# A change to a kernel

A Trainium2 kernel in Tile for eight cores. Each change is traced through the code before it is run; then its result is given, and at the end why.

## The inputs

From the reference program:

~~~python
D_MODEL = 1024
BATCH = 1
SEQ = 1024
DEPTH = 1
PLE_DIM = 256
CONV_HEADS = 8
CONV_HEAD_DIM = 64
CONV_WIDTH = CONV_HEADS * CONV_HEAD_DIM
CONV_K = 3
MLA_HEADS = 8
Q_LORA = 256
KV_LORA = 128
QK_NOPE = 64
QK_ROPE = 32
V_HEAD = 64
MLA_WIDTH = MLA_HEADS * V_HEAD
D_MIX = CONV_WIDTH + MLA_WIDTH
D_IN = 3 * CONV_WIDTH + Q_LORA + KV_LORA + QK_ROPE
D_FF = 2816
FFN_CONV_K = 3
Q_BLOCK = 128
ROPE_THETA = 10000.0
EPS = 1e-6
kernel_name = "hybrid_shortconv_mla_convffn_ple"
_first_inputs = setup_float32
_narrow_inputs = setup_float32
~~~

The reference program's inputs, by name, type and shape, before any split over the cores:

~~~text
x: bfloat16 [1, 1024, 1024]
p: bfloat16 [1, 1, 1024, 256]
norm_mix_g: bfloat16 [1, 1024]
w_in: bfloat16 [1, 1024, 1952]
conv_w: bfloat16 [1, 3, 512]
q_norm_g: bfloat16 [1, 256]
w_uq: bfloat16 [1, 256, 768]
kv_norm_g: bfloat16 [1, 128]
w_ukv: bfloat16 [1, 128, 1024]
w_o: bfloat16 [1, 1024, 1024]
norm_ffn_g: bfloat16 [1, 1024]
w_up: bfloat16 [1, 1024, 5632]
ffn_conv_w: bfloat16 [1, 3, 5632]
ffn_conv_b: bfloat16 [1, 5632]
w_down: bfloat16 [1, 2816, 1024]
ple_norm_g: bfloat16 [1, 1024]
w_ple_gate: bfloat16 [1, 1024, 1024]
w_ple_proj: bfloat16 [1, 256, 1024]
final_norm_g: bfloat16 [1024]
~~~

## The kernel

This version passes the check below. Parts that the changes do not touch are left out, as marked.

~~~python
import ml_dtypes
import numpy as np
import concourse.bass as bass
import concourse.tile as tile
from concourse import mybir
from concourse.libnrt import CoreAddress, get_dma_mask_from_physical, logical_to_physical_core_id
BF = mybir.dt.bfloat16
F32 = mybir.dt.float32
ALU = mybir.AluOpType
ACTF = mybir.ActivationFunctionType
AX = mybir.AxisListType
G8 = [list(range(8))]
D = 1024
T = 128
NH = 8
EPS = 1e-6
DFF = 2816
PW = DFF // 4
FW = 384
def input_shard_spec():
    sh = ("core_a", "core_b", "hbm")
    return {"p": (None, None, sh, None)}
def kernel(tc, ins, outs):
    nc = tc.nc
    out = outs[0]
    pid = nc.partition_id()
    E = mybir.EngineType
    par = pid % 2
# ... lines 29 to 47 left out
    with ExitStack() as es:
# ... lines 49 to 51 left out
        def after(i, j):
            tc.add_manual_dep(i.ins, j.ins.name, mybir.DependencyInfo(mybir.DependencyClass.Sync, mybir.DependencyReason.DATA),
                              reason="keep the DMA engines free for the exchange")
        nc.scalar.preload_act_table(ACTF.Exp)
        ident = cst.tile([128, 128], BF, name="ident")
        nc.scalar.dma_start(out=ident[:], in_=id_d[:, :])
        rows = cst.tile([8, 128], BF, name="rows")
        nc.scalar.dma_start(out=rows[0:8, :], in_=ins["norm_mix_g"][0].rearrange("(a b) -> a b", b=128))
        XH = act.tile([2, D], BF, name="XH", tag="fct", bufs=4)
        nc.scalar.dma_start(out=XH[0:1, :], in_=x[0, bass.ds((pid * T + 1023) % 1024, 1), :])
        nc.scalar.dma_start(out=XH[1:2, :], in_=x[0, bass.ds((pid * T + 128) % 1024, 1), :])
        wlat = wts.tile([128, 8, 416], BF, name="wlat")
        nc.sync.dma_start(out=wlat[:, 0:4, :], in_=w_in[:, 0:4, 1536:1952])
        X = act.tile([128, D], BF, name="X")
        nc.sync.dma_start(out=X[:], in_=x[0, bass.ds(pid * T, T), :])
        nc.sync.dma_start(out=wlat[:, 4:8, :], in_=w_in[:, 4:8, 1536:1952])
        wukv = wts.tile([128, 1024], BF, name="wukv")
        nc.sync.dma_start(out=wukv[:], in_=ins["w_ukv"][0])
        rows1 = cst.tile([16, 128], BF, name="rows1")
        tb = cst.tile([128, 64], F32, name="tb")
        nc.sync.dma_start(out=tb[:], in_=tbl_d[bass.ds(pid * T, T), :])
        wuq = wts.tile([128, 2, 768], BF, name="wuq")
# ... lines 74 to 77 left out
        hmk = cst.tile([128, 2], F32, name="hmk")
        late = []
        def big(nm):
            return wts.tile([128, 2048], BF, tag="big", bufs=16, name=nm)
        rows2 = cst.tile([16, 128], BF, name="rows2")
        frow = cst.tile([4, 2 * FW], BF, name="frow")
        emk = cst.tile([128, 2], F32, name="emk")
        P_t = act.tile([128, 256], BF, name="P_t")
# ... lines 86 to 94 left out
        def small():
            if smalls:
                o, i_ = smalls.pop(0)
                late.append(nc.sync.dma_start(out=o, in_=i_))
# ... lines 99 to 122 left out
        wup = wts.tile([128, 8, 2 * FW], BF, name="wup")
        w_up = ins["w_up"][0].rearrange("(kt k) n -> k kt n", k=128)
        for gu in range(2):
            late.append(nc.sync.dma_start(out=wup[:, :, 128 + 256 * gu:384 + 256 * gu], in_=w_up[:, :, bass.ds(win + gu * DFF + 64, 256)]))
        wpp = wts.tile([128, 2, D], BF, name="wpp")
        late.append(nc.sync.dma_start(out=wpp[:], in_=ins["w_ple_proj"][0].rearrange("(kt k) n -> k kt n", k=128)))
        wg = []
        late2, late3, late4, late5 = [], [], [], []
        w_gt = ins["w_ple_gate"][0].rearrange("(kt k) n -> k kt n", k=128)
        def w_gate(a, b):
            for i in range(a, b):
                v = big(f"wg{i}")[:].rearrange("k (kt n) -> k kt n", kt=2)
                (late, late, late4, late5)[i].append(nc.sync.dma_start(out=v, in_=w_gt[:, i * 2:(i + 1) * 2, :]))
                wg.extend([v[:, 0, :], v[:, 1, :]])
# ... lines 137 to 162 left out
        gfin = wts.tile([128, D], BF, name="gfin")
        late5.append(nc.sync.dma_start(out=gfin[:], in_=ins["final_norm_g"].rearrange("(o n) -> o n", o=1).broadcast_to([128, D])))
        mhalf = cst.tile([128, 2], F32, name="mhalf")
        nc.gpsimd.memset(mhalf[:], -0.5)
        def rstd_of(ms, n=128, nm="", add=None):
            r = act.tile([n, 1], F32, name="rstd" + nm)
            if add is not None:
                me = act.tile([n, 1], F32, name="mse" + nm)
                nc.gpsimd.tensor_scalar(out=me[:], in0=ms, scalar1=add, scalar2=None, op0=ALU.add)
                ms = me[:]
            nc.gpsimd.tensor_tensor(out=r[:], in0=ms, in1=mhalf[0:n, 0:1], op=ALU.pow)
            return r
        junk = act.tile([128, D], BF, name="junk")
        KH = [(0, 2), (2, 4), (4, 8)]
        kTh = [act.tile([98, 8, b - a, T], BF, name=f"kT{a}") for a, b in KH]
        kOf = [(i, h - a) for i, (a, b) in enumerate(KH) for h in range(a, b)]
        vA = act.tile([128, 8, 520], BF, name="vA")
        qT = act.tile([98, 8, T], BF, name="qT")
        yT = act.tile([128, 8, T], BF, name="yT")
        x2 = act.tile([128, D], F32, name="x2")
        wtmp = cst.tile([128, 1], F32, name="wtmp")
        pj = act.tile([128, D], F32, name="pj")
        ALL = {E.PE, E.DVE, E.Activation}
        SC = 96.0 ** -0.5
        zz = act.tile([128, 512], BF, name="zz", tag="pt", bufs=4)
        nc.gpsimd.memset(zz[:], 0.0)
        ones = act.tile([128, 128], F32, name="ones")
        nc.gpsimd.memset(ones[:], 1.0)
        kO = act.tile([98, 8, T], BF, name="kO", tag="kO")
        nc.gpsimd.memset(kO[96:98, :, :], 1.0)
        vO = act.tile([128, 8, 65], BF, name="vO")
        nc.gpsimd.memset(vO[:, :, 64:65], 1.0)
        kvs = ExitStack()
        cc = kvs.enter_context(tc.collective(replica_groups=G8, shared_outs=[k[:] for k in kTh] + [vA[:]], sems=4))
        wu8 = wukv[:].rearrange("l (h c) -> l h c", h=8)
        wq8 = wuq[:].rearrange("l k (h c) -> l k h c", h=8)
        with tc.psum_pool(name="ps1", bufs=1) as ps, tc.manual_schedule(engines=ALL | {E.Pool}):
            def tpose(dst, src, n=128):
                nc.tensor.transpose(dst, src, ident[0:n, 0:n])
            gv = cst.tile([128, 40], F32, name="gv")
            fcw = cst.tile([128, 6, 4], F32, name="fcw")
            vp = ps.tile([128, 40], BF, name="vp", tag="tp", bufs=2)
            lp = ps.tile([128, 512], F32, name="mm", bufs=5)
            cv0 = ps.tile([128, 3, 130], F32, name="cv")
            def spin(n, w=390):
                for _ in range(n):
                    nc.tensor.matmul(cv0[:].rearrange("a b c -> a (b c)")[:, 0:w], zz[:, 0:128], zz[:, 0:w], start=True, stop=True)
            spin(8)
            tpose(vp[:, 0:8], rows[0:8, :], 8)
            hT = act.tile([128, 8, 128], BF, name="hT", tag="H")
            hTn = act.tile([128, 8, 130], BF, name="hTn")
            hpA = ps.tile([128, 5, 128], BF, name="tp", bufs=2)
            hpB = ps.tile([128, 3, 128], BF, name="tp", bufs=2)
            ms = act.tile([128, 2], F32, name="ms")
# ... lines 217 to 220 left out
            msx = act.tile([128, 1], F32, name="msx")
# ... lines 222 to 230 left out
            def rstd_lat(m, nm):
                me = act.tile([128, 1], F32, name="mse" + nm)
                nc.gpsimd.tensor_scalar(out=me[:], in0=msx[:], scalar1=EPS, scalar2=m, op0=ALU.mult, op1=ALU.add)
                return rstd_of(me[:], nm=nm)
# ... lines 235 to 237 left out
            dgx = act.tile([128, 128], F32, name="dgx")
            nc.scalar.activation(dgx[:], ident[:], ACTF.Copy, scale=rs[:])
            lq = ps.tile([128, 512], F32, name="mm", bufs=5)
            for kt in range(8):
                nc.tensor.matmul(lq[:, 0:256], hT[:, kt, :], wlat[:, kt, 0:256], start=kt == 0, stop=kt == 7)
            rbp = ps.tile([128, 128], F32, name="mm", bufs=5)
            nc.tensor.matmul(rbp[:], ones[:], dgx[:], start=True, stop=True)
            rb = act.tile([128, 128], F32, name="rb")
            mk = act.tile([128, 1], F32, name="mk")
            nc.scalar.activation(junk[:, 0:128], lp[:, 256:384], ACTF.Square, scale=128.0 ** -0.5, accum_out=mk[:])
            rk = rstd_lat(mk[:], "k")
            mq = act.tile([128, 1], F32, name="mq")
# ... lines 250 to 252 left out
            vp = ps.tile([128, 40], BF, name="vp", tag="tp", bufs=2)
            tpose(vp[:, 0:15], rows1[0:15, :], 15)
            nc.scalar.copy(gv[:, 8:23], vp[:, 0:15])
            hhp = ps.tile([128, 8, 2], BF, name="hhp", tag="tp", bufs=2)
            for kt in range(8):
                tpose(hhp[:, kt, :], XH[:, kt * 128:(kt + 1) * 128], 2)
            tbr = cst.tile([128, 64], F32, name="tbr")
            nc.vector.tensor_scalar(out=tbr[:], in0=tb[:], scalar1=rs[:], scalar2=None, op0=ALU.mult)
            def rope(dst, src, h, nm, tb=tb):
                t1 = act.tile([128, h, 32], F32, name="rt1" + nm, tag="fct" if h == 8 else "rt1", bufs=4 if h == 8 else 1)
                t2 = act.tile([128, h, 32], F32, name="rt2" + nm, tag="fct" if h == 8 else "rt2", bufs=4 if h == 8 else 1)
                nc.vector.tensor_tensor(out=t1[:], in0=src, in1=tb[:, 0:32].unsqueeze(1).broadcast_to([128, h, 32]), op=ALU.mult)
                nc.vector.tensor_tensor(out=t2[:, :, 0:16], in0=src[:, :, 16:32],
                                        in1=tb[:, 32:48].unsqueeze(1).broadcast_to([128, h, 16]), op=ALU.mult)
                nc.vector.tensor_tensor(out=t2[:, :, 16:32], in0=src[:, :, 0:16],
                                        in1=tb[:, 48:64].unsqueeze(1).broadcast_to([128, h, 16]), op=ALU.mult)
                nc.vector.tensor_tensor(out=dst, in0=t1[:], in1=t2[:], op=ALU.add)
            krt = act.tile([128, 1, 32], BF, name="krt")
            rope(krt[:], lp[:, 384:416].rearrange("a (h b) -> a h b", h=1), 1, "k", tbr)
            spin(2)
            def hTn_(eng, a, b):
                eng.tensor_tensor(out=hTn[:, a:b, 1:129], in0=hT[:, a:b, :],
                                  in1=rb[:].unsqueeze(1).broadcast_to([128, b - a, 128]), op=ALU.mult)
            cN = act.tile([128, 128], BF, name="cN")
            nc.vector.tensor_scalar(out=cN[:], in0=lp[:, 256:384], scalar1=rk[:], scalar2=None, op0=ALU.mult)
            hsq = act.tile([128, 8, 2], F32, name="hsq")
            hht = act.tile([128, 8, 2], F32, name="hht")
            nc.vector.tensor_copy(hht[:], hhp[:])
            nc.vector.tensor_tensor(out=hsq[:], in0=hht[:], in1=hht[:], op=ALU.mult)
            nc.vector.tensor_tensor(out=hht[:], in0=hht[:], in1=gv[:, 0:8].unsqueeze(2).broadcast_to([128, 8, 2]), op=ALU.mult)
            cp = ps.tile([128, 128], BF, name="tp", bufs=2)
            tpose(cp[:], cN[:])
            ssp = ps.tile([128, 8, 2], F32, name="ssp", tag="tp", bufs=2)
            nc.tensor.matmul(ssp[:], ones[:], hsq[:], start=True, stop=True)
            hTn_(nc.vector, 0, 3)
            qN = act.tile([128, 256], BF, name="qN")
            nc.vector.tensor_scalar(out=qN[:], in0=lq[:, 0:256], scalar1=rq[:], scalar2=None, op0=ALU.mult)
            msh = act.tile([128, 2], F32, name="msh")
            nc.vector.tensor_reduce(out=msh[:], in_=ssp[:].rearrange("p k h -> p h k"), axis=AX.X, op=ALU.add)
            hTn_(nc.gpsimd, 5, 8)
            def conv_mm(j, i, dst):
                for kt in range(8):
                    nc.tensor.matmul(dst, wcv[j // 2][i][:, kt, (j % 2) * 128:(j % 2 + 1) * 128], hTn[:, kt, :], start=kt == 0, stop=kt == 7)
            xss = {}
            def conv_sb(j, ct, a=0, b=3):
                if a == 0:
                    xss[j] = act.tile([128, 3, 130], F32, name="xs", bufs=2)
                nc.scalar.copy(xss[j][:, a:b, :], ct)
            def conv_ops(j):
                xs = xss[j]
                u = act.tile([128, 130], F32, name="u", bufs=2)
                t = act.tile([128, 128], F32, name="cvt", bufs=2)
                t2 = [act.tile([128, 128], F32, name="cvt2", bufs=2) for _ in range(2)]
                def tap(k, dst):
                    return lambda: nc.gpsimd.tensor_scalar(out=dst[:], in0=u[:, k:k + 128], scalar1=gv[:, 11 + 4 * k + j:12 + 4 * k + j],
                                                           scalar2=None, op0=ALU.mult)
                def add(k):
                    return lambda: nc.gpsimd.tensor_tensor(out=t[:], in0=t[:], in1=t2[k][:], op=ALU.add)
                return [lambda: nc.gpsimd.tensor_tensor(out=u[:], in0=xs[:, 0, :], in1=xs[:, 1, :], op=ALU.mult),
                        tap(0, t), tap(1, t2[0]), tap(2, t2[1]), add(0), add(1),
                        lambda: nc.gpsimd.tensor_tensor(out=yT[:, j, :], in0=xs[:, 2, 1:129], in1=t[:], op=ALU.mult)]
            def conv_dve(j):
                xs = xss[j]
                u = act.tile([128, 130], F32, name="u", bufs=2)
                nc.vector.tensor_tensor(out=u[:], in0=xs[:, 0, :], in1=xs[:, 1, :], op=ALU.mult)
                t = act.tile([128, 128], F32, name="cvt", bufs=2)
                nc.vector.tensor_scalar(out=t[:], in0=u[:, 0:128], scalar1=gv[:, 11 + j:12 + j], scalar2=None, op0=ALU.mult)
                for k in (1, 2):
                    nc.vector.scalar_tensor_tensor(out=t[:], in0=u[:, k:k + 128], scalar=gv[:, 11 + 4 * k + j:12 + 4 * k + j], in1=t[:],
                                                   op0=ALU.mult, op1=ALU.add)
                nc.vector.tensor_tensor(out=yT[:, j, :], in0=xs[:, 2, 1:129], in1=t[:], op=ALU.mult)
            def ksend(i):
                a, b = KH[i]
                return cc.remote_dma_broadcast_einops(
                    kTh[i][:].rearrange("d r h t -> d r (h t)"), kO[:, a:b, :].rearrange("d h t -> d (h t)"),
                    remote_sem=cc.sems[i], repeat="R p f -> S p R f")
            kps = []
            for h0, h1 in ((0, 2), (2, 4)):
                kp = ps.tile([96, h1 - h0, 128], F32, name="mm", bufs=5)
                nc.tensor.matmul(kp[64:96], krt[:, 0, :], ident[:].unsqueeze(1).broadcast_to([128, h1 - h0, 128]), start=True, stop=True)
                kps.append(kp)
            cT = act.tile([128, 128], BF, name="cT")
            nc.scalar.activation(cT[:], cp[:], ACTF.Copy, scale=gv[:, 8:9])
            qp = ps.tile([128, 2, 128], BF, name="tp", bufs=2)
            qnT = act.tile([128, 2, 128], BF, name="qnT")
            for k in range(2):
                tpose(qp[:, k, :], qN[:, k * 128:(k + 1) * 128])
            nc.vector.tensor_tensor(out=qnT[:], in0=qp[:], in1=gv[:, 9:11].unsqueeze(2).broadcast_to([128, 2, 128]), op=ALU.mult)
            for i, h0 in enumerate((0, 2)):
                for h in (h0, h0 + 1):
                    nc.tensor.matmul(kps[i][0:64, h - h0, :], wu8[:, h, 0:64], cT[:], start=True, stop=True)
            nc.scalar.copy(kO[0:96, 0:2, :], kps[0][:])
            inc = [ksend(0)]
            nc.scalar.copy(kO[0:96, 2:4, :], kps[1][:])
            inc.append(ksend(1))
            rh = act.tile([128, 2], F32, name="rh")
            nc.gpsimd.tensor_scalar(out=rh[:], in0=msh[:], scalar1=1.0 / D, scalar2=EPS, op0=ALU.mult, op1=ALU.add)
            nc.gpsimd.tensor_tensor(out=rh[:], in0=rh[:], in1=mhalf[:], op=ALU.pow)
            nc.gpsimd.tensor_tensor(out=rh[:], in0=rh[:], in1=hmk[:], op=ALU.mult)
            hTn_(nc.vector, 3, 5)
            rp = ps.tile([128, 8, 32], F32, name="mm", bufs=5)
            for k in range(2):
                nc.tensor.matmul(rp[:], qnT[:, k, :], wq8[:, k, :, 64:96], start=k == 0, stop=k == 1)
            k4 = ps.tile([96, 4, 128], F32, name="mm", bufs=5)
            nc.tensor.matmul(k4[64:96], krt[:, 0, :], ident[:].unsqueeze(1).broadcast_to([128, 4, 128]), start=True, stop=True)
            for h in range(4, 8):
                nc.tensor.matmul(k4[0:64, h - 4, :], wu8[:, h, 0:64], cT[:], start=True, stop=True)
            vp2 = ps.tile([128, 512], F32, name="mm", bufs=5)
            nc.tensor.matmul(vp2[:], cT[:], wu8[:, :, 64:128], start=True, stop=True)
            nc.scalar.copy(kO[0:96, 4:8, :], k4[:])
            nc.scalar.copy(vO[:, :, 0:64], vp2[:].rearrange("t (h c) -> t h c", h=8))
            inc.append(ksend(2))
            trig = cc.last_trigger
            qrt = act.tile([128, 8, 32], BF, name="qrt")
            rope(qrt[:], rp[:], 8, "q")
            nc.vector.tensor_tensor(out=hTn[:, :, 0:130:129], in0=hht[:], in1=rh[:].unsqueeze(1).broadcast_to([128, 8, 2]), op=ALU.mult)
            qps = [ps.tile([96, 2, 128], F32, name="mm", bufs=5) for _ in range(4)]
            for h in range(8):
                for k in range(2):
                    nc.tensor.matmul(qps[h // 2][0:64, h % 2, :], wq8[:, k, h, 0:64], qnT[:, k, :], start=k == 0, stop=k == 1)
            for h in range(8):
                nc.tensor.matmul(qps[h // 2][64:96, h % 2, :], qrt[:, h, :], ident[:], start=True, stop=True)
            for i in range(4):
                (nc.vector.tensor_copy if i % 2 == 0 else nc.scalar.copy)(qT[0:96, 2 * i:2 * i + 2, :], qps[i][:])
            with kvs:
                incv = cc.remote_dma_broadcast_einops(vA[:], vO[:].rearrange("t h c -> t (h c)"),
                                                      remote_sem=cc.sems[3], repeat="R p f -> S p R f")
                for dm in late:
                    after(dm, trig)
                for i, n, dst in ((0, inc[0], kTh[0][:]), (1, inc[1], kTh[1][:]), (2, inc[2], kTh[2][:]), (3, incv, vA[:])):
                    cc.wait_inc(cc.sems[i], n, acquire=[dst])
        yM = act.tile([128, 8, 64], BF, name="yM")
        x1 = act.tile([128, D], F32, name="x1")
        x1b = act.tile([128, D], BF, name="H")
        m1 = act.tile([128, 4], F32, name="m1")
        hfO = act.tile([128, 8, T], BF, name="hfO", tag="kO")
        hfT = act.tile([128, 64 * T], BF, name="hfT")
        HC = [(0, 1), (1, 2), (2, 4), (4, 6), (6, 8)]
        hfA = [hfT[:, a * 8 * T:b * 8 * T].rearrange("p (r k t) -> p r k t", r=8, k=b - a) for a, b in HC]
        hfk = [hfA[i][:, :, kt - a, :] for i, (a, b) in enumerate(HC) for kt in range(a, b)]
        hfs = ExitStack()
        with tc.psum_pool(name="ps2", bufs=1, reuse_waits="tile") as ps, tc.manual_schedule(engines=ALL | {E.Pool}):
            nms, s1t, m3s, pts, os_ = {}, {}, {}, {}, {}
            def S(i):
                h, n = i // 2, i % 2
                s1 = s1t[i] = ps.tile([128, 512], F32, name="s1", bufs=3)
                nc.tensor.matmul(s1[:], qT[0:96, h, :], kTh[kOf[h][0]][0:96, n * 4:(n + 1) * 4, kOf[h][1], :], start=True, stop=True)
            def R(i):
                b, c = i // 4, i % 4
                if c == 0:
                    nms[b] = act.tile([128, 2, 2], F32, name="nm", bufs=2)
                nc.vector.tensor_reduce(out=nms[b][:, c // 2, c % 2:c % 2 + 1], in_=s1t[i][:], axis=AX.X, op=ALU.max, negate=True)
            def M(b):
                m3 = m3s[b] = act.tile([128, 2, 2], BF, name="m3", bufs=2)
                mm = act.tile([128, 2], F32, name="mmn", bufs=2)
                for e in range(2):
                    nc.gpsimd.tensor_scalar(out=mm[:, e:e + 1], in0=nms[b][:, e, 0:1], scalar1=nms[b][:, e, 1:2], scalar2=None, op0=ALU.min)
                nc.gpsimd.tensor_copy(m3[:, :, 0], mm[:])
                nc.gpsimd.tensor_tensor(out=m3[:, :, 1], in0=mm[:], in1=m3[:, :, 0], op=ALU.subtract)
            def mp_(b):
                mp = ps.tile([2, 2, 128], BF, name="mp", bufs=1)
                for i in range(2):
                    nc.tensor.transpose(mp[:, i, :], m3s[b][:, i, :], ident[:])
                nc.scalar.copy(qT[96:98, b * 2:b * 2 + 2, :], mp[:])
            def s2_(h, n):
                s2 = ps.tile([128, 4, 128], F32, name="s2", bufs=2)
                for r in range(4):
                    nc.tensor.matmul(s2[:, r, :], kTh[kOf[h][0]][:, n * 4 + r, kOf[h][1], :], qT[:, h, :], start=True, stop=True)
                pt = pts[h, n] = act.tile([128, 4, 128], BF, name="pt", bufs=4)
                nc.scalar.activation(pt[:], s2[:], ACTF.Exp, scale=SC)
            def o_(h, n):
                b, i = h // 2, h % 2
                if i == 0 and n == 0:
                    os_[b] = ps.tile([128, 2, 65], F32, name="o", bufs=1)
                for r in range(4):
                    nc.tensor.matmul(os_[b][:, i, :], pts[h, n][:, r, :], vA[:, n * 4 + r, h * 65:(h + 1) * 65],
                                     start=n == 0 and r == 0, stop=n == 1 and r == 3)
            def N(b):
                o = os_[b]
                rz = act.tile([128, 2], F32, name="rz", bufs=2)
                nc.vector.reciprocal(rz[:], o[:, :, 64])
                nc.vector.tensor_tensor(out=yM[:, b * 2:b * 2 + 2, :], in0=o[:, :, 0:64],
                                        in1=rz[:].unsqueeze(2).broadcast_to([128, 2, 64]), op=ALU.mult)
            def y_(b):
                yp = ps.tile([128, 128], BF, name="yp", tag="mp", bufs=1)
                nc.tensor.transpose(yp[:], yM[:, 2 * b:2 * b + 2, :].rearrange("a b c -> a (b c)"), ident[:])
                nc.scalar.copy(yT[:, 4 + b, :], yp[:])
            def rows_T():
                vp = ps.tile([128, 40], BF, name="vp", tag="mp", bufs=1)
                nc.tensor.transpose(vp[:, 0:16], rows2[:], ident[0:16, 0:16])
                srcs = [frow[:, 128 + 256 * gu + 128 * i:256 + 256 * gu + 128 * i] for i in range(2) for gu in range(2)]
                srcs += [frow[:, bass.ds(par * 640, 128)], frow[:, bass.ds(640 - par * 640, 128)]]
                for i, src in enumerate(srcs):
                    nc.tensor.transpose(vp[:, 16 + i * 4:20 + i * 4], src, ident[0:4, 0:4])
                nc.scalar.copy(gv[:, 24:40], vp[:, 0:16])
                nc.scalar.copy(fcw[:].rearrange("p i k -> p (i k)"), vp[:, 16:40])
            op = []
            hx = slice(0, 512), slice(512, 768), slice(768, 1024)
            def x_():
                for n in range(3):
                    op.append(ps.tile([128, 512], F32, name="s1", bufs=3)[:, 0:hx[n].stop - hx[n].start])
                    nc.tensor.matmul(op[n], ident[:], X[:, hx[n]], start=True, stop=False)
            def w_(kt, last=False, ns=(0, 1, 2)):
                for n in ns:
                    nc.tensor.matmul(op[n], yT[:, kt, :], wo[kt][:, hx[n]], start=False, stop=last)
            cvt = {}
            def cv_(j, c, t=None, k=None):
                t = j if t is None else t
                k = c if k is None else k
                if k == 0:
                    cvt[t] = ps.tile([128, 3, 130], F32, name="cv", bufs=1)
                conv_mm(j, (0, 2, 1)[c], cvt[t][:, k, :])
            pq = []
            hfc = []
            def pump(n):
                for f in pq[:n]:
                    f()
                del pq[:n]
            def SR(i):
                S(i)
                if i % 4 == 3 and i > 8:
                    N(i // 4 - 2)
                R(i)
                if i % 4 == 3:
                    M(i // 4)
                    if i == 7:
                        hfc.append(hfs.enter_context(tc.collective(replica_groups=G8, shared_outs=[hfT[:]], sems=5)))
                    pump(4)
# ... lines 481 to 551 left out
            rows_T()
            nc.scalar.activation(wtmp[:], pts[7, 1][:, 0, 0:1], ACTF.Silu)
            for kt in (1, 4, 5, 2):
                w_(kt)
# ... lines 556 to 559 left out
            ms1 = act.tile([128, 1], F32, name="msf")
            def sq1(n):
                nc.scalar.activation(junk[:, hx[n]], op[n], ACTF.Square, scale=float(D) ** -0.5, accum_out=m1[:, n:n + 1])
            sq1(0)
            sq1(2)
            nc.vector.tensor_copy(x1b[:, hx[1]], op[1])
            sqj = act.tile([128, 256], F32, name="gt", tag="fct", bufs=4)
            nc.vector.tensor_tensor_reduce(out=sqj[:], in0=x1b[:, hx[1]], in1=x1b[:, hx[1]], scale=1.0 / D, scalar=EPS,
                                           op0=ALU.mult, op1=ALU.add, accum_out=m1[:, 1:2])
            nc.vector.tensor_scalar(out=ms1[:], in0=m1[:, 0:1], scalar1=m1[:, 1:2], scalar2=m1[:, 2:3], op0=ALU.add, op1=ALU.add)
            r1 = rstd_of(ms1[:], nm="f")
            nc.scalar.copy(x1b[:, hx[0]], op[0])
            nc.vector.tensor_copy(x1b[:, hx[2]], op[2])
            dg = act.tile([128, 128], BF, name="dg")
            nc.vector.tensor_scalar(out=dg[:], in0=ident[:], scalar1=r1[:], scalar2=None, op0=ALU.mult)
            for n in range(3):
                nc.scalar.copy(x1[:, hx[n]], op[n])
        with tc.psum_pool(name="ps3", bufs=1, reuse_waits="tile") as ps:
            pjp = [ps.tile([128, 512], F32, name="pj", bufs=2) for _ in range(2)]
            pp = ps.tile([128, 2, 128], BF, name="pp")
            spt = ps.tile([128, 256], F32, name="spin")
            with hfs:
                cc = hfc[0]
                incs = []
                def send(c):
                    incs.append(cc.remote_dma_broadcast_einops(
                        hfA[c].rearrange("p r a t -> p r (a t)"), hfO[:, HC[c][0]:HC[c][1], :].rearrange("p a t -> p (a t)"),
                        remote_sem=cc.sems[c], repeat="R p f -> S p R f"))
                    if c == 3:
                        for dm in late2:
                            after(dm, cc.last_trigger)
                wsp = wup[:, 0, :]
                with tc.manual_schedule(engines={E.PE, E.DVE, E.Activation}):
                    for _ in range(5):
                        nc.tensor.matmul(spt[:], wsp[:, 128:256], wsp[:, 128:384], start=True, stop=True)
                    for c, (a, b) in enumerate(HC):
                        hp = ps.tile([128, 2, 128], F32, name="tp", bufs=4)
                        for kt in range(a, b):
                            nc.tensor.matmul(hp[:, kt - a, :], x1b[:, kt * 128:(kt + 1) * 128], dg[:], start=True, stop=True)
                        if c in (1, 3):
                            for kt in range(a, b):
                                nc.scalar.activation(hfO[:, kt, :], hp[:, kt - a, :], ACTF.Copy, scale=gv[:, 24 + kt:25 + kt])
                        else:
                            nc.vector.tensor_tensor(out=hfO[:, a:b, :], in0=hp[:, 0:b - a, :],
                                                    in1=gv[:, 24 + a:24 + b].unsqueeze(2).broadcast_to([128, b - a, 128]), op=ALU.mult)
                        send(c)
                with tc.manual_schedule(engines={E.PE, E.DVE, E.Activation}):
                    pT = act.tile([128, 2, 128], BF, name="pT")
                    for k in range(2):
                        nc.tensor.transpose(pp[:, k, :], P_t[:, k * 128:(k + 1) * 128], ident[:])
                    nc.scalar.copy(pT[:], pp[:])
                    for _ in range(3):
                        nc.tensor.matmul(spt[:], wsp[:, 128:256], wsp[:, 128:384], start=True, stop=True)
                    for n in range(2):
                        for k in range(2):
                            nc.tensor.matmul(pjp[n][:], pT[:, k, :], wpp[:, k, n * 512:(n + 1) * 512], start=k == 0, stop=k == 1)
                    for _ in range(2):
                        nc.tensor.matmul(spt[:], wsp[:, 128:256], wsp[:, 128:384], start=True, stop=True)
                    for n in range(2):
                        nc.scalar.copy(pj[:, n * 512:(n + 1) * 512], pjp[n][:])
                for c in range(len(HC)):
                    cc.wait_inc(cc.sems[c], incs[c], acquire=[hfA[c]])
        sT = act.tile([128, 4, 8, T], BF, name="sT", tag="vA")
        sA = [sT[:, 0], sT[:, 1], sT[64:128, 2], sT[64:128, 3]]
        wtap = act.tile([128, 2], F32, name="wtap")
        sB = act.tile([128, D], BF, name="sB")
        nc.gpsimd.memset(sB[64:128, :], 0.0)
        with tc.collective(replica_groups=G8, shared_outs=[sT[:]], sems=4) as cc:
          with tc.psum_pool(name="ps4", bufs=1, reuse_waits="tile") as ps, tc.manual_schedule(engines=ALL | {E.Pool}):
            incs = []
            def up_tile():
                return ps.tile([128, 8, 128], F32, name="up", bufs=4)
            def center(a, w, n):
                t = act.tile([128, D], F32, name="fct", bufs=4)[:, 0:n]
                nc.scalar.activation(t, a, ACTF.Identity, bias=w[3], scale=w[1])
                return t
            def outer(t, a, w, n):
                nc.vector.scalar_tensor_tensor(out=t[:, 1:n], in0=a[:, 0:n - 1], scalar=w[0], in1=t[:, 1:n], op0=ALU.mult, op1=ALU.add)
                nc.vector.scalar_tensor_tensor(out=t[:, 0:n - 1], in0=a[:, 1:n], scalar=w[2], in1=t[:, 0:n - 1], op0=ALU.mult, op1=ALU.add)
            def conv(a, w, n):
                t = center(a, w, n)
                outer(t, a, w, n)
                return t
            def taps(i):
                return [fcw[:, i, k:k + 1] for k in range(4)]
            def send(i, src, dms):
                incs.append(cc.remote_dma_broadcast_einops(sA[i], src.rearrange("c (r t) -> c r t", r=8),
                                                           remote_sem=cc.sems[i], rearrange="R P S F -> S P R F"))
                for dm in dms:
                    after(dm, cc.last_trigger)
            nc.vector.tensor_tensor(out=wtap[:], in0=fcw[:, 5, 0:3:2], in1=emk[:], op=ALU.mult)
            def up(i, seq):
                ab = [up_tile() for _ in range(2)]
                for kt, gu in seq:
                    for n in range(2):
                        nc.tensor.matmul(ab[gu][:, n * 4:(n + 1) * 4, :], wup[:, kt, 128 + 256 * gu + 128 * i:256 + 256 * gu + 128 * i],
                                         hfk[kt][:, n * 4:(n + 1) * 4, :], start=kt == 0, stop=kt == 7)
                return [a[:].rearrange("c r t -> c (r t)") for a in ab]
            def glu(i, ts, dms):
                nc.scalar.activation(ts[0], ts[0], ACTF.Silu)
                sO = act.tile([128, D], BF, name="sO", bufs=2)
                nc.gpsimd.tensor_tensor(out=sO[:], in0=ts[0], in1=ts[1], op=ALU.mult)
                send(i, sO[:], dms)
            ab0 = up(0, [(kt, gu) for kt in range(8) for gu in range(2)])
            t0 = [None, conv(ab0[1], taps(1), D)]
            t0[0] = conv(ab0[0], taps(0), D)
            ab1 = up(1, [(kt, gu) for gu in (1, 0) for kt in range(8)])
            t1 = [None, conv(ab1[1], taps(3), D)]
            glu(0, t0, late3)
            t1[0] = conv(ab1[0], taps(2), D)
            glu(1, t1, late4)
            a = up_tile()
            for kt in range(8):
                for n in range(2):
                    nc.tensor.matmul(a[:, n * 4:(n + 1) * 4, :], wup[:, kt, bass.ds(par * 640, 128)],
                                     hfk[kt][:, n * 4:(n + 1) * 4, :], start=kt == 0, stop=kt == 7)
            tA = conv(a[:].rearrange("c r t -> c (r t)"), taps(4), D)
            a = up_tile()
            af = a[:].rearrange("c r t -> c (r t)")
            for kt in range(8):
                w = wup[:, kt, bass.ds(640 - par * 640, 128)]
                nc.tensor.matmul(a[:, 0:4, :], w, hfk[kt][:, bass.ds(par * 4, 4), :], start=kt == 0, stop=kt == 7)
                i = [k for k, (x0, x1_) in enumerate(HC) if x0 <= kt < x1_][0]
                m = HC[i][1] - HC[i][0]
                o = HC[i][0] * 8 * T + (kt - HC[i][0]) * T + 3 * m * T + T - 1
                nc.tensor.matmul(af[:, 512:514], w, hfT[:, o:o + (m - 1) * T + 2:(m - 1) * T + 1], start=kt == 0, stop=kt == 7)
            t = conv(af[:, 0:512], taps(5), 512)
            eg = act.tile([128, 2], F32, name="eg")
            nc.vector.tensor_tensor(out=eg[:], in0=af[:, 512:514], in1=wtap[:], op=ALU.mult)
            nc.vector.tensor_tensor(out=t[:, 0:512:511], in0=t[:, 0:512:511], in1=eg[:], op=ALU.add)
            sgA = act.tile([128, D], F32, name="fct", bufs=4)[64:128]
            nc.scalar.activation(sgA, tA[0:64], ACTF.Silu)
            sO = act.tile([128, D], BF, name="sO", bufs=2)
            nc.vector.tensor_tensor(out=sO[64:128, :], in0=sgA, in1=tA[64:128], op=ALU.mult)
            send(2, sO[64:128, :], [])
            sg = act.tile([128, D], F32, name="fct", bufs=4)[64:128, 0:512]
# ... lines 696 to 698 left out
          for i in range(4):
            cc.wait_inc(cc.sems[i], incs[i], acquire=[sA[i]])
        nc.scalar.copy(sT[0:64, 2, 0:4, :], sT[64:128, 2, 4:8, :])
        nc.scalar.activation(wtmp[64:128], sT[64:128, 2, 0, 0:1], ACTF.Sigmoid)
        bS = act.tile([128, 2, T], BF, name="bS")
# ... lines 704 to 706 left out
        x2b = act.tile([128, D], BF, name="H")
        ppT = act.tile([128, 8, T], BF, name="ppT")
        with tc.psum_pool(name="ps5", bufs=1, reuse_waits="tile") as ps, \
# ... lines 710 to 712 left out
            gps = [ps.tile([128, 512], F32, name=f"gp{q}")[:, 0:cols[q].stop - cols[q].start] for q in range(2)]
            hp = [ps.tile([128, 2, 256], F32, name="tp", bufs=2)]
            hp.append(ps.tile([128, 2, 256], F32, name="tp", bufs=2))
            dn = [ps.tile([128, 512], F32, name=f"dn{n}")[:, 0:dcol[n].stop - dcol[n].start] for n in range(3)]
            gps.append(ps.tile([128, 512], F32, name="gp2")[:, 0:256])
            m2 = act.tile([128, 4], F32, name="m2")
            def dn_(i, n):
                for r in range(len(wd[i])):
                    nc.tensor.matmul(dn[n], bS[:, r, :] if i == 3 else sT[:, i, r, :], wd[i][r][:, dcol[n]],
                                     start=(i == 0 and r == 0), stop=(i == 3 and r == 1))
            def x2_(n):
                nc.vector.tensor_tensor(out=x2b[:, dcol[n]], in0=dn[n], in1=x1[:, dcol[n]], op=ALU.add)
            def sq2(n):
                nc.scalar.activation(junk[:, dcol[n]], x2b[:, dcol[n]], ACTF.Square, scale=float(D) ** -0.5, accum_out=m2[:, n:n + 1])
            def x2f(n):
                nc.vector.tensor_tensor(out=x2[:, dcol[n]], in0=dn[n], in1=x1[:, dcol[n]], op=ALU.add)
            def t2_(c):
                if c >= 2:
                    hp.append(ps.tile([128, 2, 256], F32, name="tp", bufs=2))
                for i in range(2):
                    nc.tensor.matmul(hp[c][:, i, 0:128], x2b[:, (2 * c + i) * 128:(2 * c + i + 1) * 128], ident[:], start=True, stop=True)
            def ev(c):
                if c % 2 == 0:
                    for i in range(2):
                        kt = 2 * c + i
                        nc.scalar.activation(ppT[:, kt, :], hp[c][:, i, 0:128], ACTF.Copy, scale=gv[:, 32 + kt:33 + kt])
                else:
                    nc.vector.tensor_tensor(out=ppT[:, 2 * c:2 * c + 2, :], in0=hp[c][:, :, 0:128],
                                            in1=gv[:, 32 + 2 * c:34 + 2 * c].unsqueeze(2).broadcast_to([128, 2, 128]), op=ALU.mult)
            def gate(q, k0, k1):
                for kt in range(k0, k1):
                    nc.tensor.matmul(gps[q], ppT[:, kt, :], wg[kt][:, cols[q]], start=kt == 0, stop=kt == 7)
# ... lines 745 to 767 left out
            ms2 = act.tile([128, 1], F32, name="msp")
# ... lines 769 to 774 left out
            gps.append(ps.tile([128, 512], F32, name="dn0")[:, 0:128])
# ... lines 776 to 778 left out
            m4 = act.tile([128, 4], F32, name="m4")
            m5 = act.tile([128, 2], F32, name="m5")
            gts = {}
            def sg_(q):
                gts[q] = act.tile([128, 512], F32, name="gt", tag="fct", bufs=4)[:, 0:cols[q].stop - cols[q].start]
                nc.scalar.activation(gts[q], gps[q], ACTF.Sigmoid, scale=r2[:])
            def mu_(q):
                nc.vector.tensor_tensor(out=gts[q], in0=gts[q], in1=pj[:, cols[q]], op=ALU.mult)
            def ad_(q):
                nc.vector.tensor_tensor(out=x3[:, cols[q]], in0=gts[q], in1=x2[:, cols[q]], op=ALU.add)
            def sq(q, sl):
                nc.scalar.activation(junk[:, sl], x3[:, sl], ACTF.Square, scale=float(D) ** -0.5, accum_out=m4[:, q:q + 1])
            def fin(q):
                nc.gpsimd.tensor_tensor(out=xg[:, cols[q]], in0=x3[:, cols[q]], in1=gfin[:, cols[q]], op=ALU.mult)
# ... lines 793 to 808 left out
            oO = act.tile([128, D], BF, name="oO")
            nc.vector.tensor_scalar(out=oO[:, 0:640], in0=xg[:, 0:640], scalar1=rz[:], scalar2=None, op0=ALU.mult)
            nc.scalar.activation(oO[:, 640:1024], xg[:, 640:1024], ACTF.Copy, scale=rz[:])
        with ExitStack():
            oA = act.tile([128, 8, D], BF, name="oA", tag="hfT")
            rows_of = out[0].rearrange("(r t) n -> t r n", r=8)
            with tc.collective(replica_groups=G8, shared_outs=[oA[:]], sems=7) as cc:
                def route(arm, src, dst):
                    base = arm.logical - arm.logical % 8
                    a, b = (logical_to_physical_core_id(base + r, arm.node_id_4) for r in (src, dst))
                    return CoreAddress.from_physical(b), get_dma_mask_from_physical(a, b)
                for arm in tc.SwitchCoreId([E.Pool, E.SP, E.Activation], n=128):
                    rank = arm.logical % 8
                    if rank == 0:
                        cc.wait_entry_barrier(synchronizes=[])
                        nc.sync.dma_start(out=rows_of[:, 0, :], in_=oO[:])
                        for g, (r0, r1) in enumerate(((1, 2), (2, 3), (3, 4), (4, 5), (5, 6), (6, 7), (7, 8))):
                            total = sum(bin(route(arm, r, 0)[1]).count("1") for r in range(r0, r1))
                            cc.wait_inc(cc.sems[g], total, acquire=[oA[:, r0:r1, :]])
                            (nc.sync if r0 < 4 else nc.scalar).dma_start(out=rows_of[:, r0:r1, :], in_=oA[:, r0:r1, :])
                    else:
# ... lines 830 to 833 left out
~~~

## The check

Each version is built for the chip and then run in the instruction-level simulator with its race detector on. The run must end, and the outputs must be finite and agree with the reference within bounds. A version can fail by a data race, a semaphore race, a deadlock, NaN or inf, wrong values, a read of memory that it has not written, or a refusal by the build. The simulator fills memory that was never written with NaN and refuses most reads of bytes that still belong to an earlier tile. Tile gives a tile its slot at its first write; tiles of one tag take their slots in the order in which the code first writes them, while other ready work may be reordered; a deadlock over slots is found when the kernel is built.

## Change 1, to the kernel above

~~~diff
--- before.py
+++ after.py
@@ -284,7 +284,6 @@
             tpose(cp[:], cN[:])
             ssp = ps.tile([128, 8, 2], F32, name="ssp", tag="tp", bufs=2)
             nc.tensor.matmul(ssp[:], ones[:], hsq[:], start=True, stop=True)
-            hTn_(nc.vector, 0, 3)
             qN = act.tile([128, 256], BF, name="qN")
             nc.vector.tensor_scalar(out=qN[:], in0=lq[:, 0:256], scalar1=rq[:], scalar2=None, op0=ALU.mult)
             msh = act.tile([128, 2], F32, name="msh")
@@ -333,14 +332,14 @@
                 kps.append(kp)
             cT = act.tile([128, 128], BF, name="cT")
             nc.scalar.activation(cT[:], cp[:], ACTF.Copy, scale=gv[:, 8:9])
+            for i, h0 in enumerate((0, 2)):
+                for h in (h0, h0 + 1):
+                    nc.tensor.matmul(kps[i][0:64, h - h0, :], wu8[:, h, 0:64], cT[:], start=True, stop=True)
             qp = ps.tile([128, 2, 128], BF, name="tp", bufs=2)
             qnT = act.tile([128, 2, 128], BF, name="qnT")
             for k in range(2):
                 tpose(qp[:, k, :], qN[:, k * 128:(k + 1) * 128])
             nc.vector.tensor_tensor(out=qnT[:], in0=qp[:], in1=gv[:, 9:11].unsqueeze(2).broadcast_to([128, 2, 128]), op=ALU.mult)
-            for i, h0 in enumerate((0, 2)):
-                for h in (h0, h0 + 1):
-                    nc.tensor.matmul(kps[i][0:64, h - h0, :], wu8[:, h, 0:64], cT[:], start=True, stop=True)
             nc.scalar.copy(kO[0:96, 0:2, :], kps[0][:])
             inc = [ksend(0)]
             nc.scalar.copy(kO[0:96, 2:4, :], kps[1][:])
@@ -349,7 +348,7 @@
             nc.gpsimd.tensor_scalar(out=rh[:], in0=msh[:], scalar1=1.0 / D, scalar2=EPS, op0=ALU.mult, op1=ALU.add)
             nc.gpsimd.tensor_tensor(out=rh[:], in0=rh[:], in1=mhalf[:], op=ALU.pow)
             nc.gpsimd.tensor_tensor(out=rh[:], in0=rh[:], in1=hmk[:], op=ALU.mult)
-            hTn_(nc.vector, 3, 5)
+            hTn_(nc.vector, 0, 3)
             rp = ps.tile([128, 8, 32], F32, name="mm", bufs=5)
             for k in range(2):
                 nc.tensor.matmul(rp[:], qnT[:, k, :], wq8[:, k, :, 64:96], start=k == 0, stop=k == 1)
@@ -357,14 +356,12 @@
             nc.tensor.matmul(k4[64:96], krt[:, 0, :], ident[:].unsqueeze(1).broadcast_to([128, 4, 128]), start=True, stop=True)
             for h in range(4, 8):
                 nc.tensor.matmul(k4[0:64, h - 4, :], wu8[:, h, 0:64], cT[:], start=True, stop=True)
-            vp2 = ps.tile([128, 512], F32, name="mm", bufs=5)
-            nc.tensor.matmul(vp2[:], cT[:], wu8[:, :, 64:128], start=True, stop=True)
             nc.scalar.copy(kO[0:96, 4:8, :], k4[:])
-            nc.scalar.copy(vO[:, :, 0:64], vp2[:].rearrange("t (h c) -> t h c", h=8))
             inc.append(ksend(2))
             trig = cc.last_trigger
             qrt = act.tile([128, 8, 32], BF, name="qrt")
             rope(qrt[:], rp[:], 8, "q")
+            hTn_(nc.vector, 3, 5)
             nc.vector.tensor_tensor(out=hTn[:, :, 0:130:129], in0=hht[:], in1=rh[:].unsqueeze(1).broadcast_to([128, 8, 2]), op=ALU.mult)
             qps = [ps.tile([96, 2, 128], F32, name="mm", bufs=5) for _ in range(4)]
             for h in range(8):
@@ -374,6 +371,9 @@
                 nc.tensor.matmul(qps[h // 2][64:96, h % 2, :], qrt[:, h, :], ident[:], start=True, stop=True)
             for i in range(4):
                 (nc.vector.tensor_copy if i % 2 == 0 else nc.scalar.copy)(qT[0:96, 2 * i:2 * i + 2, :], qps[i][:])
+            vp2 = ps.tile([128, 512], F32, name="mm", bufs=5)
+            nc.tensor.matmul(vp2[:], cT[:], wu8[:, :, 64:128], start=True, stop=True)
+            nc.scalar.copy(vO[:, :, 0:64], vp2[:].rearrange("t (h c) -> t h c", h=8))
             with kvs:
                 incv = cc.remote_dma_broadcast_einops(vA[:], vO[:].rearrange("t h c -> t (h c)"),
                                                       remote_sem=cc.sems[3], repeat="R p f -> S p R f")
@@ -385,6 +385,7 @@
         x1 = act.tile([128, D], F32, name="x1")
         x1b = act.tile([128, D], BF, name="H")
         m1 = act.tile([128, 4], F32, name="m1")
+        pT = act.tile([128, 2, 128], BF, name="pT")
         hfO = act.tile([128, 8, T], BF, name="hfO", tag="kO")
         hfT = act.tile([128, 64 * T], BF, name="hfT")
         HC = [(0, 1), (1, 2), (2, 4), (4, 6), (6, 8)]
@@ -446,6 +447,10 @@
                     nc.tensor.transpose(vp[:, 16 + i * 4:20 + i * 4], src, ident[0:4, 0:4])
                 nc.scalar.copy(gv[:, 24:40], vp[:, 0:16])
                 nc.scalar.copy(fcw[:].rearrange("p i k -> p (i k)"), vp[:, 16:40])
+                pp = ps.tile([128, 2, 128], BF, name="pp", tag="mp", bufs=1)
+                for k in range(2):
+                    nc.tensor.transpose(pp[:, k, :], P_t[:, k * 128:(k + 1) * 128], ident[:])
+                nc.scalar.copy(pT[:], pp[:])
             op = []
             hx = slice(0, 512), slice(512, 768), slice(768, 1024)
             def x_():
@@ -574,61 +579,61 @@
             nc.vector.tensor_scalar(out=dg[:], in0=ident[:], scalar1=r1[:], scalar2=None, op0=ALU.mult)
             for n in range(3):
                 nc.scalar.copy(x1[:, hx[n]], op[n])
-        with tc.psum_pool(name="ps3", bufs=1, reuse_waits="tile") as ps:
+        with tc.psum_pool(name="ps3", bufs=1, reuse_waits="tile") as ps, tc.manual_schedule(engines={E.PE, E.DVE, E.Activation}):
+            cc = hfc[0]
+            incs = []
+            wsp = wup[:, 0, :]
+            def send(c):
+                incs.append(cc.remote_dma_broadcast_einops(
+                    hfA[c].rearrange("p r a t -> p r (a t)"), hfO[:, HC[c][0]:HC[c][1], :].rearrange("p a t -> p (a t)"),
+                    remote_sem=cc.sems[c], repeat="R p f -> S p R f"))
+                if c == 3:
+                    for dm in late2:
+                        after(dm, cc.last_trigger)
+            hps = [ps.tile([128, 2, 128], F32, name="tp", bufs=4) for _ in range(4)]
             pjp = [ps.tile([128, 512], F32, name="pj", bufs=2) for _ in range(2)]
-            pp = ps.tile([128, 2, 128], BF, name="pp")
             spt = ps.tile([128, 256], F32, name="spin")
-            with hfs:
-                cc = hfc[0]
-                incs = []
-                def send(c):
-                    incs.append(cc.remote_dma_broadcast_einops(
-                        hfA[c].rearrange("p r a t -> p r (a t)"), hfO[:, HC[c][0]:HC[c][1], :].rearrange("p a t -> p (a t)"),
-                        remote_sem=cc.sems[c], repeat="R p f -> S p R f"))
-                    if c == 3:
-                        for dm in late2:
-                            after(dm, cc.last_trigger)
-                wsp = wup[:, 0, :]
-                with tc.manual_schedule(engines={E.PE, E.DVE, E.Activation}):
-                    for _ in range(5):
-                        nc.tensor.matmul(spt[:], wsp[:, 128:256], wsp[:, 128:384], start=True, stop=True)
-                    for c, (a, b) in enumerate(HC):
-                        hp = ps.tile([128, 2, 128], F32, name="tp", bufs=4)
-                        for kt in range(a, b):
-                            nc.tensor.matmul(hp[:, kt - a, :], x1b[:, kt * 128:(kt + 1) * 128], dg[:], start=True, stop=True)
-                        if c in (1, 3):
-                            for kt in range(a, b):
-                                nc.scalar.activation(hfO[:, kt, :], hp[:, kt - a, :], ACTF.Copy, scale=gv[:, 24 + kt:25 + kt])
-                        else:
-                            nc.vector.tensor_tensor(out=hfO[:, a:b, :], in0=hp[:, 0:b - a, :],
-                                                    in1=gv[:, 24 + a:24 + b].unsqueeze(2).broadcast_to([128, b - a, 128]), op=ALU.mult)
-                        send(c)
-                with tc.manual_schedule(engines={E.PE, E.DVE, E.Activation}):
-                    pT = act.tile([128, 2, 128], BF, name="pT")
-                    for k in range(2):
-                        nc.tensor.transpose(pp[:, k, :], P_t[:, k * 128:(k + 1) * 128], ident[:])
-                    nc.scalar.copy(pT[:], pp[:])
-                    for _ in range(3):
-                        nc.tensor.matmul(spt[:], wsp[:, 128:256], wsp[:, 128:384], start=True, stop=True)
-                    for n in range(2):
-                        for k in range(2):
-                            nc.tensor.matmul(pjp[n][:], pT[:, k, :], wpp[:, k, n * 512:(n + 1) * 512], start=k == 0, stop=k == 1)
-                    for _ in range(2):
-                        nc.tensor.matmul(spt[:], wsp[:, 128:256], wsp[:, 128:384], start=True, stop=True)
-                    for n in range(2):
-                        nc.scalar.copy(pj[:, n * 512:(n + 1) * 512], pjp[n][:])
-                for c in range(len(HC)):
-                    cc.wait_inc(cc.sems[c], incs[c], acquire=[hfA[c]])
+            for n in range(2):
+                for k in range(2):
+                    nc.tensor.matmul(pjp[n][:], pT[:, k, :], wpp[:, k, n * 512:(n + 1) * 512], start=k == 0, stop=k == 1)
+            for _ in range(5):
+                nc.tensor.matmul(spt[:], wsp[:, 128:256], wsp[:, 128:384], start=True, stop=True)
+            for c, (a, b) in enumerate(HC):
+                hp = hps[c] if c < 4 else ps.tile([128, 2, 128], F32, name="tp", bufs=4)
+                for kt in range(a, b):
+                    nc.tensor.matmul(hp[:, kt - a, :], x1b[:, kt * 128:(kt + 1) * 128], dg[:], start=True, stop=True)
+                if c in (1, 3):
+                    for kt in range(a, b):
+                        nc.scalar.activation(hfO[:, kt, :], hp[:, kt - a, :], ACTF.Copy, scale=gv[:, 24 + kt:25 + kt])
+                else:
+                    nc.vector.tensor_tensor(out=hfO[:, a:b, :], in0=hp[:, 0:b - a, :],
+                                            in1=gv[:, 24 + a:24 + b].unsqueeze(2).broadcast_to([128, b - a, 128]), op=ALU.mult)
+                send(c)
+            for n in range(2):
+                nc.scalar.copy(pj[:, n * 512:(n + 1) * 512], pjp[n][:])
+        ups = ExitStack()
+        ps = ups.enter_context(tc.psum_pool(name="ps4", bufs=1, reuse_waits="tile"))
+        def up_tile():
+            return ps.tile([128, 8, 128], F32, name="up", bufs=4)
+        def wup_(kt, i, gu):
+            return wup[:, kt, 128 + 256 * gu + 128 * i:256 + 256 * gu + 128 * i]
+        abs_ = [[up_tile() for _ in range(2)] for _ in range(2)]
+        with tc.manual_schedule(engines={E.PE}):
+            for i in range(2):
+                for kt in range(8):
+                    for gu in range(2):
+                        nc.tensor.matmul(abs_[i][gu][:, bass.ds(pid, 1), :], wup_(kt, i, gu), hfO[:, kt, :], start=kt == 0, stop=False)
+        with hfs:
+            for c in range(len(HC)):
+                cc.wait_inc(cc.sems[c], incs[c], acquire=[hfA[c]])
         sT = act.tile([128, 4, 8, T], BF, name="sT", tag="vA")
         sA = [sT[:, 0], sT[:, 1], sT[64:128, 2], sT[64:128, 3]]
         wtap = act.tile([128, 2], F32, name="wtap")
         sB = act.tile([128, D], BF, name="sB")
         nc.gpsimd.memset(sB[64:128, :], 0.0)
         with tc.collective(replica_groups=G8, shared_outs=[sT[:]], sems=4) as cc:
-          with tc.psum_pool(name="ps4", bufs=1, reuse_waits="tile") as ps, tc.manual_schedule(engines=ALL | {E.Pool}):
+          with ups, tc.manual_schedule(engines=ALL | {E.Pool}):
             incs = []
-            def up_tile():
-                return ps.tile([128, 8, 128], F32, name="up", bufs=4)
             def center(a, w, n):
                 t = act.tile([128, D], F32, name="fct", bufs=4)[:, 0:n]
                 nc.scalar.activation(t, a, ACTF.Identity, bias=w[3], scale=w[1])
@@ -648,13 +653,13 @@
                 for dm in dms:
                     after(dm, cc.last_trigger)
             nc.vector.tensor_tensor(out=wtap[:], in0=fcw[:, 5, 0:3:2], in1=emk[:], op=ALU.mult)
+            runs = [((1 - pid // 4) * 4, 4), ((pid // 4) * 4 + (1 - (pid // 2) % 2) * 2, 2), (pid // 2 * 2 + 1 - par, 1)]
             def up(i, seq):
-                ab = [up_tile() for _ in range(2)]
                 for kt, gu in seq:
-                    for n in range(2):
-                        nc.tensor.matmul(ab[gu][:, n * 4:(n + 1) * 4, :], wup[:, kt, 128 + 256 * gu + 128 * i:256 + 256 * gu + 128 * i],
-                                         hfk[kt][:, n * 4:(n + 1) * 4, :], start=kt == 0, stop=kt == 7)
-                return [a[:].rearrange("c r t -> c (r t)") for a in ab]
+                    for o, n in runs:
+                        nc.tensor.matmul(abs_[i][gu][:, bass.ds(o, n), :], wup_(kt, i, gu), hfk[kt][:, bass.ds(o, n), :],
+                                         start=kt == 0 and n == 4, stop=kt == 7 and n != 2)
+                return [a[:].rearrange("c r t -> c (r t)") for a in abs_[i]]
             def glu(i, ts, dms):
                 nc.scalar.activation(ts[0], ts[0], ACTF.Silu)
                 sO = act.tile([128, D], BF, name="sO", bufs=2)
~~~

### Trace

1. Hunks in order.
 - (a) `hTn_(nc.vector, 0, 3)` leaves its early place.
 - (b) The four `kps` nope matmuls move ahead of the `qp` transposes (tags "mm", "tp").
 - (c) `hTn_(nc.vector, 0, 3)` stands where `(3, 5)` stood, and `(3, 5)` goes after `rope(qrt...)`.
 - (d) `vp2` (tag "mm") and the copy into `vO` go behind the `qT` evacuations.
 - (e) `pT` is declared earlier; its transposes move into `rows_T`, with `pp` under tag "mp", bufs=1.
 - (f) ps3 becomes one manual schedule: `pjp` matmuls first, `hps` made ahead, `pj` copies last.
 - (g) ps4 opens early through `ups`. Four "up" tiles receive the own block from `hfO` at `bass.ds(pid, 1)`; `with hfs` shrinks to the waits.
 - (h) `up` does the other seven blocks through `runs`.

2. Hunks (a) and (c): does any reader of `hTn` come before its writers? DVE now does `qN`, `msh`, `qnT`, `hTn_ 0:3`, rope, `hTn_ 3:5`, then `hTn[:, :, 0:130:129]`. Pool writes 5:8. The printed readers are `conv_mm` through `cv_`, defined in ps2, after all of these. The sources `hT` and `rb` are SBUF tiles made earlier. Tile sees the accesses, so the halo and centre columns are complete before a conv. These moves change timing alone.

3. Hunk (b): is `cT` ready, and can the "tp" slots lock? `cT` is written by ACT from `cp`, just before the moved matmuls. Tag "tp" with 2 slots runs hhp, cp, ssp, qp. `qp` needs a slot freed by `cp` (read by the `cT` activation) or by `ssp` (read by the `msh` reduce). Neither waits on `qp`: ACT issues `cT` first and DVE issues `msh` before `qnT`. Written bits: `kp[64:96]` was started on quadrant 2, and `kps[i][0:64, ...]` starts on quadrants 0 and 1. The Trainium skill's PSUM page confines a start's clearing to the quadrants written. Within quadrants 0-1 the second head's start clears bits only, and nothing accumulates further. Values hold.

4. Hunk (d): the five "mm" slots. First writes in order: lp, lq, rbp, kp0, kp1, rp, k4, qps0, qps1, qps2, qps3, vp2. qps3 is first written at h=6, before the `qrt` matmuls. Its slot can come from rp's release, that is the DVE `rope(qrt[:], rp[:], ...)`, which stands earlier on DVE and waits only for rp matmuls already issued. `vp2` can use the slot freed by k4's release by `nc.scalar.copy(kO[0:96, 4:8, :], k4[:])`, earlier on ACT. No cycle. Is `vO` complete when sent? Columns 0:64 come from the moved copy, column 64 from the memset, both before `incv`. `trig` is still taken after `ksend(2)`, and that send needs nothing from `vp2`.

5. Hunk (e): the "mp" slot. In `rows_T`, `vp` is freed by the two ACT copies into `gv` and `fcw`. The `pp` transposes then wait for them, and ACT copies `pT` after. PE and ACT hold this order, so one slot suffices. `pp` is 512 bytes per partition, inside the bank, and its BF dtype equals that of `P_t`. Does `P_t`'s load hang on something later? Its DMA is in left-out lines. The `small()` helper shown appends to `late`, released by `trig`, which precedes ps2. Nothing printed ties `P_t` to `late2`.

6. Hunk (f): banks are tp 4, pj 2, spin 1, seven in all. The fifth `hp` (c=4) can take the slot of `hps[0]`, released by the DVE multiply at c=0, earlier on DVE. `pjp[n]` gets k=0 with start and k=1 without, each filling its own bank; `spt` has a separate bank. `pj` copies follow the `hfO` activations on ACT and no PE work in ps3 needs them. `wpp` is in `late`, behind `trig`. `hps` is created before it is written, and a slot is given at first write, so this reserves nothing wrong.

7. Hunk (g): space and pool order. An "up" tile is 8*128*4 = 4096 bytes, two banks; four take all 8. ps3 is closed by then, and ps4 writes wait for ps3's readers (`hp` evacuations, `pj` copies), none of which waits on ps4. `ups` closes at `with ups, ...`, so no other PSUM pool overlaps. `hfs` closes after `cc.wait_inc` on all five `incs`, still with `cc = hfc[0]`; the new `cc` is bound later. The early matmuls read `hfO`, fully written by the five HC groups (0,1),(1,2),(2,4),(4,6),(6,8), while the sends only read it. Reading it beside a send is no conflict.

8. Do the first and second phase accumulate correctly? One bank holds 4 blocks of 128 fp32.
 Core 0: own block 0. At kt=0, start clears bank 0's bits and sets columns 0-127; kt 1..7 add.
 `runs` = (4,4), (2,2), (1,1). For kt=0: blocks 4-7 start in bank 1; blocks 2-3 go without start, bits clear, overwrite; block 1 likewise. kt=3 adds everywhere. kt=7 adds, with stop on n=4 and n=1.
 Core 5: own 5, bank 1. `runs` = (0,4), (4+(1-0)*2=6, 2), (4+1-1=4, 1). Blocks 0-3, 6-7, 4: all seven.
 Core 7: (0,4), (4+0=4, 2), (6+1-1=6, 1): all seven besides 7.
 Core 2: (4,4), (0+0=0, 2), (2+1-0=3, 1): complete.
 The n=4 start hits only the other bank, so the own partial sum survives. Other tiles lie in other banks.

9. Is the own block the same number as before? The broadcast puts `hfO` of rank r into block r of `hfA`, the layout the old full-width loop used for all eight, and the convs take token order from it. `hfO` and `hfT` are both BF. Own block with stop=False: the PSUM page gives the stop flag no effect, and the bank's last matmul (n=1) carries it anyway.

10. Are dynamic outputs legal? Offsets stay in 0..7: 4+4=8, 6+2=8, 7+1=8, and no run crosses a bank. Sizes 512, 256 and 128 fit one bank. `par` already drives PE operand offsets here, as `hfk[kt][:, bass.ds(par * 4, 4), :]`; as a PSUM output a register offset is new. The Trainium skill tells of register-held PSUM offsets for VectorE and ScalarE and states no bar for a matmul; whether the builder minds cannot be settled from print.

11. Slots in the last phase: the fifth `up_tile` (`a`) needs an `abs_[0]` tile freed by `conv(ab0[...])` on ACT and DVE, issued earlier and waiting only on `up(0)`. `up(1)` writes tiles that already own slots. `hfk` reads follow `wait_inc` with `acquire=[hfA[c]]`. No race appears.

12. Weighing: no printed line yields a certain fault. The riskiest new access is the own-block accumulation shared with `runs` in one bank, closed by `start=kt == 0 and n == 4`, which never starts in the own bank. The remaining doubt is the build's handling of register-offset matmul outputs, then left-out load order. The forecast is a pass.

Verdict before the run: it passes the check (chance of passing: 80 in 100).

### Result

The version passed the check.

## Why change 1 passed

A near version deadlocked:

~~~text
concourse.bass_interp.DeadlockException: Deadlock detected!
Tile pp_910 (needed by I-911, InstMatmult from kernel.py::451) is waiting for a slot of tag 'mp' of pool 'ps2' (bufs=1); all of that tag's slots are held by vp_901.
If the tiles on a line above must be live at the same time, raise bufs= for their tag or give some of them another tag.
Core 0, ins I-178, InstDMACopy from kernel.py::142 deadlocked waiting for instruction I-993, InstRemoteDMABroadcastHostgenTriggerAnt from kernel.py::587 to complete in instruction I-178
[cut]
~~~

From that version to this one:

~~~diff
--- before.py
+++ after.py
@@ -447,9 +447,9 @@
                     nc.tensor.transpose(vp[:, 16 + i * 4:20 + i * 4], src, ident[0:4, 0:4])
                 nc.scalar.copy(gv[:, 24:40], vp[:, 0:16])
+                nc.scalar.copy(fcw[:].rearrange("p i k -> p (i k)"), vp[:, 16:40])
                 pp = ps.tile([128, 2, 128], BF, name="pp", tag="mp", bufs=1)
                 for k in range(2):
                     nc.tensor.transpose(pp[:, k, :], P_t[:, k * 128:(k + 1) * 128], ident[:])
                 nc.scalar.copy(pT[:], pp[:])
-                nc.scalar.copy(fcw[:].rearrange("p i k -> p (i k)"), vp[:, 16:40])
             op = []
             hx = slice(0, 512), slice(512, 768), slice(768, 1024)
@@ -623,5 +623,5 @@
                 for kt in range(8):
                     for gu in range(2):
-                        nc.tensor.matmul(abs_[i][gu][:, bass.ds(pid, 1), :], wup_(kt, i, gu), hfO[:, kt, :], start=kt == 0, stop=kt == 7)
+                        nc.tensor.matmul(abs_[i][gu][:, bass.ds(pid, 1), :], wup_(kt, i, gu), hfO[:, kt, :], start=kt == 0, stop=False)
         with hfs:
             for c in range(len(HC)):
@@ -659,5 +659,5 @@
                     for o, n in runs:
                         nc.tensor.matmul(abs_[i][gu][:, bass.ds(o, n), :], wup_(kt, i, gu), hfk[kt][:, bass.ds(o, n), :],
-                                         start=kt == 0, stop=kt == 7)
+                                         start=kt == 0 and n == 4, stop=kt == 7 and n != 2)
                 return [a[:].rearrange("c r t -> c (r t)") for a in abs_[i]]
             def glu(i, ts, dms):
~~~

The easiest place to break is the single "mp" slot in `rows_T`. `vp` is read twice on ACT: `nc.scalar.copy(gv[:, 24:40], vp[:, 0:16])` and the `fcw` copy from `vp[:, 16:40]`. Here both stand before `pp` and before `nc.scalar.copy(pT[:], pp[:])`. The slot's release therefore depends only on ACT instructions earlier in the manual order, and the `pp` transposes can start.

The near version put the `fcw` copy after the `pT` copy. Under `tc.manual_schedule`, ACT then waited at `pT` for `pp`; `pp` needed the slot held by `vp`; `vp` was released only by the `fcw` copy behind `pT`. The message names the slot part of this: "Tile pp_910 ... waiting for a slot of tag 'mp' ... held by vp_901"; the order of the two ACT copies is read from the diff. The waiting I-178 DMA is likely a consequence, held on a later send.

The near version also lacked `start=kt == 0 and n == 4`. With `start=kt == 0`, the n=2 and n=1 runs would start in the own block's bank, clearing bits over the 2 KiB bank (the PSUM skill page), so the n=2 run's kt=1 matmul, without start, would overwrite its kt=0 term (the n=1 run, started last, would keep its own), and the own block's finished sum would survive only because nothing writes it again. That fault was hidden by the deadlock: not run.

The trace in hindsight. The forecast was right. Step 5 decided the slot question, naming both ACT copies as the release of `vp` before `pT`; step 8 decided the accumulation, and its runs recount correctly for cores 0, 2, 5 and 7. In step 8 "bank 0's bits" for core 0 and the other-bank start for n=4 agree with the code: blocks 0-3 and 4-7 lie in separate 2 KiB banks. Step 4's slot question recounts: the releases of rp and k4 leave slots for qps3 and vp2. Step 5 left `P_t`'s load to unseen lines and step 10 left the register-offset matmul output open; the pass settles both for the build and simulator, while the chip is not run.

To carry over. When a tile joins a bufs=1 tag inside a manual schedule, check that every reader of the slot's previous tile stands, on its engine, before any instruction that waits for the new tile. When several matmul groups are open at once in one PSUM bank on the same quadrants, check that only the first matmul issued there has start.
